# A change to a kernel

A Trainium2 kernel in Tile for eight cores. Each change is traced through the code before it is run; then its result is given, and at the end why.

## The inputs

From the reference program:

~~~python
D_MODEL = 1024
BATCH = 1
SEQ = 2048
DEPTH = 1
D_MIX = D_MODEL
A_HEADS = 4
A_HEAD_DIM = 128
A_WIDTH = A_HEADS * A_HEAD_DIM
SGU_CHUNK = 128
B_HEADS = 4
B_HEAD_V = 128
B_HEAD_K = 64
B_WIDTH_V = B_HEADS * B_HEAD_V
B_WIDTH_K = B_HEADS * B_HEAD_K
GATE_RANK = 16
GATE_TAU = 16.0
GLA_CHUNK = 64
OFF_U = 0
OFF_V = OFF_U + A_WIDTH
OFF_Q = OFF_V + A_WIDTH
OFF_K = OFF_Q + B_WIDTH_K
OFF_BV = OFF_K + B_WIDTH_K
OFF_G = OFF_BV + B_WIDTH_V
OFF_LR = OFF_G + B_WIDTH_V
D_IN = OFF_LR + GATE_RANK
D_FF = 2816
CONV_K = 3
EPS = 1e-6
kernel_name = "hybrid_sgu_gla_convffn_block"
_first_inputs = setup_float32
_narrow_inputs = setup_float32
~~~

The reference program's inputs, by name, type and shape, before any split over the cores:

~~~text
x: bfloat16 [1, 2048, 1024]
norm_mix_pre: bfloat16 [1, 1024]
w_in: bfloat16 [1, 1024, 2576]
sgu_ln_g: bfloat16 [1, 512]
sgu_ln_b: bfloat16 [1, 512]
sgu_w_s: bfloat16 [1, 4, 128, 128]
sgu_b: bfloat16 [1, 4, 128]
gla_w_gk: bfloat16 [1, 16, 256]
gla_b_gk: bfloat16 [1, 256]
gla_norm_g: bfloat16 [1, 128]
w_out: bfloat16 [1, 1024, 1024]
norm_mix_post: bfloat16 [1, 1024]
norm_ffn_pre: bfloat16 [1, 1024]
w_up: bfloat16 [1, 1024, 5632]
conv_w: bfloat16 [1, 3, 5632]
conv_b: bfloat16 [1, 5632]
w_down: bfloat16 [1, 2816, 1024]
norm_ffn_post: bfloat16 [1, 1024]
~~~

## The kernel

This version passes the check below. Parts that the changes do not touch are left out, as marked.

~~~python
import numpy as np
import concourse.bass as bass
import concourse.tile as tile
from concourse import mybir
from concourse.libnrt import (
    TRN2_NUM_CORES_PER_NODE,
    PhysicalAddress,
    get_dma_mask_from_physical,
    logical_to_physical_core_id,
)
BF = mybir.dt.bfloat16
F32 = mybir.dt.float32
I32 = mybir.dt.int32
ALU = mybir.AluOpType
AF = mybir.ActivationFunctionType
AX = mybir.AxisListType
ET = mybir.EngineType
NT = 2
P = 128
D = 1024
KO = 8
DFF = 2816
FT = 22
EPS = 1e-6
NW = 11
BIG = 1e18
NF = 3
def input_shard_spec():
    return {"x": (None, ("core_a", "core_b", "hbm"), None)}
def kernel(tc, ins, outs):
    nc = tc.nc
    PE, V, S, G, SY = nc.tensor, nc.vector, nc.scalar, nc.gpsimd, nc.sync
    groups = [list(range(8))]
    ins = {k: v[tuple([slice(None)] * len(v.shape))] for k, v in ins.items()}
    x_in = ins["x"][0]
    w_in = ins["w_in"][0].rearrange("(ko p) c -> p ko c", p=P)
# ... lines 37 to 48 left out
    with ExitStack() as es:
        cpool = es.enter_context(tc.sbuf_pool(name="const", bufs=1))
        wpool = es.enter_context(tc.sbuf_pool(name="w", bufs=NW))
        kpool = es.enter_context(tc.sbuf_pool(name="keep", bufs=1))
        pspool = es.enter_context(tc.psum_pool(name="ps", bufs=8))
        def ps(dt=F32, shape=(P, 512), nm="ps"):
            return pspool.tile(list(shape), dt, tag="ps", name=nm)
        es.enter_context(tc.manual_schedule(engines=None))
        x = kpool.tile([P, NT, D], BF, name="x")
        r0 = cpool.tile([16, P], BF, name="r0")
        wgk = cpool.tile([17, 256], BF, name="wgk")
        lrw = cpool.tile([P, KO, 16], BF, name="lrw")
        SY.dma_start(out=x[:, 0, :], in_=x_in[0:P, :])
        S.dma_start(out=r0[0:8, :], in_=ins["norm_mix_pre"][0].rearrange("(a b) -> a b", b=P))
        SY.dma_start(out=x[:, 1, :], in_=x_in[P:2 * P, :])
        S.dma_start(out=r0[8:16, :], in_=ins["norm_ffn_pre"][0].rearrange("(a b) -> a b", b=P))
        SY.dma_start(out=lrw[:], in_=w_in[:, :, 2560:2576])
# ... lines 66 to 74 left out
        wt = {}
        def load(i, after=None):
            kind, a = chunks[i]
            tl = wpool.tile([P, 4096], BF, tag="w", name=f"w{i}")
            dm = []
            if kind == "in":
                v = tl[:].rearrange("p (k c) -> p k c", k=8)
                n = 256 if i == 0 else 512
                for c in ((256, 0) if i == 0 else (0,)):
                    dm.append(SY.dma_start(out=v[:, :, c:c + n], in_=w_in[:, :, a + c:a + c + n]))
            elif kind == "out":
                v = tl[:].rearrange("p (k c) -> p k c", k=4)
                dm.append(SY.dma_start(out=v, in_=w_out[:, a:a + 4, :]))
            elif kind == "up":
                v = tl[:].rearrange("p (k h c) -> p k h c", k=8, h=2)
                for h in range(2):
                    dm.append(SY.dma_start(out=v[:, :, h, :],
                                           in_=w_up[:, :, h * DFF + a * 256:h * DFF + (a + 1) * 256]))
            else:
                n = min(4, FT - 4 * a)
                v = tl[:].rearrange("p (k c) -> p k c", k=4)
                dm.append(SY.dma_start(out=v[:, 0:n, :], in_=w_dn[:, 4 * a:4 * a + n, :]))
            wt[i] = v
            if after is not None:
                tc.add_manual_dep(dm[0].ins, after.ins.name,
                                  mybir.DependencyInfo(mybir.DependencyClass.Sync, mybir.DependencyReason.DATA),
                                  reason="the exchange goes ahead of this load")
        load(0)
        SY.dma_start(out=wgk[0:16, :], in_=ins["gla_w_gk"][0])
        SY.dma_start(out=wgk[16:17, :], in_=ins["gla_b_gk"])
        load(1)
        ws = cpool.tile([P, 4, P], BF, name="ws")
        SY.dma_start(out=ws[:], in_=ins["sgu_w_s"][0].rearrange("h t s -> t h s"))
        lng = cpool.tile([P, 512], BF, name="lng")
        SY.dma_start(out=lng[:], in_=ins["sgu_ln_g"].partition_broadcast(P))
        lnb = cpool.tile([P, 512], BF, name="lnb")
        SY.dma_start(out=lnb[:], in_=ins["sgu_ln_b"].partition_broadcast(P))
        load(2)
        pid = SY.partition_id()
        prev_s = cpool.tile([P, 24], F32, name="prev_s")
        SY.dma_start(out=prev_s[:], in_=prev_d[bass.ds(pid, 1), :, :].rearrange("o p f -> (o p) f"))
        load(3)
        bs = cpool.tile([1, 512], BF, name="bs")
        SY.dma_start(out=bs[:], in_=ins["sgu_b"].rearrange("o h t -> o (h t)"))
        gng = cpool.tile([1, P], BF, name="gng")
        SY.dma_start(out=gng[:], in_=ins["gla_norm_g"])
        cw = ins["conv_w"][0].rearrange("i (f c) -> i f c", c=P)
        r1 = cpool.tile([88, P], BF, name="r1")
        SY.dma_start(out=r1[:], in_=ins["conv_w"][0, 0:2, :].rearrange("i (f c) -> (i f) c", c=P))
        r2 = cpool.tile([88, P], BF, name="r2")
        SY.dma_start(out=r2[0:44, :], in_=cw[2])
        SY.dma_start(out=r2[44:88, :], in_=ins["conv_b"][0].rearrange("(f c) -> f c", c=P))
        load(4)
        epsc = cpool.tile([P, 1], F32, name="epsc")
        V.memset(epsc[:], EPS)
        ones_f = cpool.tile([P, P], BF, name="ones_f")
        V.memset(ones_f[:], 1.0)
        onesr = cpool.tile([P, P], F32, name="onesr")
        V.memset(onesr[:], 1.0)
        sp0 = cpool.tile([P, 1], F32, name="sp0")
        S.activation(sp0[:], epsc[:], AF.Softplus)
        ident = cpool.tile([P, P], BF, name="ident")
        G.affine_select(out=ident[:], in_=ones_f[:], pattern=[[-1, P]], compare_op=ALU.is_equal,
                        fill=0.0, base=0, channel_multiplier=1)
        nhalf = cpool.tile([P, 4], F32, name="nhalf")
        G.memset(nhalf[:], -0.5)
        lrT = cpool.tile([17, NT * P], BF, name="lrT")
        G.memset(lrT[:], 1.0)
        tri = cpool.tile([P, P], BF, name="tri")
        G.affine_select(out=tri[:], in_=ones_f[:], pattern=[[1, P]], compare_op=ALU.is_ge,
                        fill=0.0, base=0, channel_multiplier=-1)
        ea = es.enter_context(ExitStack())
        apool = ea.enter_context(tc.sbuf_pool(name="act", bufs=1))
        spool = ea.enter_context(tc.sbuf_pool(name="small", bufs=2))
        attnT = [apool.tile([P, 4, P], BF, name=f"attnT{t}") for t in range(NT)]
        uab = apool.tile([P, 2, 256], BF, name="uab")
        sinb = apool.tile([P, 2, 256], BF, name="sinb")
        rec = kpool.tile([P, 8, 130], I32, name="rec")
        recb = rec[:].bitcast(BF)
        hal = kpool.tile([P, 8, KO], I32, name="hal")
        ccx = es.enter_context(ExitStack())
        cc = ccx.enter_context(tc.collective(replica_groups=groups, shared_outs=[rec[:], hal[:]], sems=2))
        rsem, hsem = cc.sems
        def keep_warm(n, dst):
            for _ in range(n):
                PE.matmul(dst[:, 0:P], ones_f[:], ones_f[:], start=True, stop=True)
        gcol = cpool.tile([P, 16], F32, name="gcol")
        gpre = gcol[:, 0:8]
        gffn = gcol[:, 8:16]
        hT = apool.tile([P, KO, NT * P], BF, name="hT")
        msx = kpool.tile([P, NT], F32, name="msx")
        xtp = {}
        def x_transpose(t):
            for g, (lo, hi) in enumerate(((0, 5), (5, 8))):
                tp = ps(BF, (P, 1024), f"xT{t}{g}")
                xtp[t, g] = tp[:].rearrange("p (k c) -> p k c", k=8)
                for k in range(lo, hi):
                    PE.transpose(xtp[t, g][:, k, :], x[:, t, k * P:(k + 1) * P], ident[:])
        def x_sq(t):
            junk = spool.tile([P, D], BF, tag="junk", name=f"junk{t}", bufs=1)
            S.activation(junk[:], x[:, t, :], AF.Square, scale=1.0 / 32, accum_out=msx[:, t:t + 1])
# ... lines 176 to 191 left out
        msxe = kpool.tile([P, NT], F32, name="msxe")
        V.tensor_scalar(msxe[:], msx[:], EPS, None, ALU.add)
        msx4 = kpool.tile([P, NT], F32, name="msx4")
        V.tensor_scalar(msx4[:], msxe[:], 4.0, None, ALU.mult)
        rs = kpool.tile([P, NT], F32, name="rs")
        G.tensor_tensor(rs[:], msxe[:], nhalf[:, 0:NT], ALU.pow)
        dg = spool.tile([P, NT, P], F32, name="dg", bufs=1)
        for t in range(NT):
            V.tensor_scalar(dg[:, t, :], ident[:], rs[:, t:t + 1], None, ALU.mult)
        rsh = kpool.tile([P, NT], F32, name="rsh")
# ... lines 202 to 213 left out
        def qk(dst, m, off):
            for k in range(KO):
                PE.matmul(dst[:, m * 256:(m + 1) * 256], wqk[:, k, off + m * P:off + (m + 1) * P], hT[:, k, :],
                          start=k == 0, stop=k == KO - 1)
# ... lines 218 to 221 left out
        rsb = apool.tile([P, 256], F32, name="rsb")
# ... lines 223 to 229 left out
        gk = apool.tile([P, NT, 256], BF, name="gk")
        S.activation(gk[:].rearrange("p t f -> p (t f)"), pg[:], AF.Softplus, scale=-1.0)
        S.activation(sp0[:], gk[:, 0, 0:1], AF.Exp, scale=-1.0)
        kT = apool.tile([P, 4, P], BF, name="kT")
# ... lines 234 to 242 left out
        bT = apool.tile([P, 4, P], F32, name="bT")
        V.tensor_copy(bT[:].rearrange("p a i -> p (a i)"), pb[:])
        nb = apool.tile([P, 6], F32, name="nb")
# ... lines 246 to 248 left out
        ed = apool.tile([P, 6, P], BF, name="ed")
# ... lines 250 to 252 left out
        pd = apool.tile([P, 4], F32, name="pd")
        pay = apool.tile([P, 130], I32, name="pay")
# ... lines 255 to 258 left out
        qT = apool.tile([P, 4, P], BF, name="qT")
        V.scalar_tensor_tensor(qT[:].rearrange("p (m t) i -> p m (t i)", m=2),
                               pq[:].rearrange("p (m n) -> p m n", m=2), 0.125, rsb2, ALU.mult, ALU.mult)
        kdT = apool.tile([P, 6, P], BF, name="kdT")
# ... lines 263 to 266 left out
        for b in range(4):
            n = 32 * (b + 1)
            dk = spool.tile([P, 4, n], F32, tag=f"dk{b}", name=f"dk{b}", bufs=1)
            G.tensor_tensor(dk[:], bT[:, :, 0:n], cen[:, :, b, 15:16].to_broadcast([P, 4, n]), ALU.subtract)
            dks.append(dk)
        vb = apool.tile([P, NT, 512], BF, name="vb")
        pkd = ps(BF, (P, 1024), "pkd")
        kd = apool.tile([P, 6, P], BF, name="kd")
        def vb_mm(t):
            pv = ps(nm=f"pv{t}")
            for k in range(KO):
                PE.matmul(pv[:], hT[:, k, t * P:(t + 1) * P], wt[1][:, k, :], start=k == 0, stop=k == KO - 1)
            S.activation(vb[:, t, :], pv[:], AF.Copy, scale=rs[:, t:t + 1])
# ... lines 280 to 284 left out
        dq = apool.tile([P, 4, P], F32, name="dq")
# ... lines 286 to 288 left out
        eb = apool.tile([P, 4, P], BF, name="eb")
# ... lines 290 to 294 left out
        va = apool.tile([P, NT, 512], BF, name="va")
        pva = [None, None]
        def va_mm(t, lo, hi):
            if lo == 0:
                pva[t] = ps(nm=f"pva{t}")
            for k in range(lo, hi):
                PE.matmul(pva[t][:], hT[:, k, t * P:(t + 1) * P], wt[2][:, k, :], start=k == 0, stop=k == KO - 1)
        qi = apool.tile([P, 4, P], BF, name="qi")
        V.tensor_tensor(qi[:], qT[:], eb[:], ALU.mult)
        qg = apool.tile([P, 2, P], BF, name="qg")
        for m in range(2):
            G.tensor_scalar(qg[:, m, :], qi[:, 2 * m + 1, :], pd[:, 2 * m:2 * m + 1], None, ALU.mult)
        qc = apool.tile([P, 4, P], BF, name="qc")
        V.scalar_tensor_tensor(qc[:], dq[:], BIG, qT[:], ALU.min, ALU.mult)
        kc = [apool.tile([P, 4, 32 * (b + 1)], BF, name=f"kc{b}") for b in range(4)]
        def kc_op(b):
            V.scalar_tensor_tensor(kc[b][:], dks[b][:], BIG, kT[:, :, 0:32 * (b + 1)], ALU.min, ALU.mult)
# ... lines 312 to 322 left out
        def head_of(t_, s):
            return t_[s * 64:(s + 1) * 64, :].rearrange("p (m s v) -> p m s v", m=2, s=2)[:, :, s, :]
# ... lines 325 to 328 left out
        cc.wait_inc(rsem, 16, acquire=[rec[:]])
        load(5, after=sent1)
        load(6)
        load(7)
        gpost = cpool.tile([P, D], BF, name="gpost")
        SY.dma_start(out=gpost[:], in_=ins["norm_mix_post"].partition_broadcast(P))
        gfpost = cpool.tile([P, D], BF, name="gfpost")
        SY.dma_start(out=gfpost[:], in_=ins["norm_ffn_post"].partition_broadcast(P))
        for i in range(8, NW):
            load(i)
        S.activation(dks[3][:], dks[3][:], AF.Exp, scale=1.0 / 16)
        for s in range(2):
            S.activation(uab[s * 64:(s + 1) * 64, :, s * P:(s + 1) * P], head_of(pU, s), AF.Copy)
        S.activation(sp0[:], dks[3][:, 0, 0:1], AF.Gelu)
        for b in range(4):
            kc_op(b)
        cwT = cpool.tile([P, 2, 88], F32, name="cwT")
        pc = ps(BF, (P, 1024), "pc")
        for i, r in enumerate((r1, r2)):
            PE.transpose(pc[:, i * 88:(i + 1) * 88], r[:], ident[0:88, 0:88])
        PE.transpose(pc[:, 176:177], gng[:], ident[0:1, 0:1])
        V.tensor_copy(cwT[:].rearrange("p a f -> p (a f)"), pc[:, 0:176])
        gngc = cpool.tile([P, 1], F32, name="gngc")
        V.tensor_copy(gngc[:], pc[:, 176:177])
        pws = ps(BF, (P, 1024), "pws")
        wsT = cpool.tile([P, 4, P], BF, name="wsT")
        for h in range(4):
            PE.transpose(pws[:, h * P:(h + 1) * P], ws[:, h, :], ident[:])
        V.tensor_tensor(wsT[:], pws[:, 0:512].rearrange("p (h t) -> p h t", h=4),
                        tri[:].unsqueeze(1).to_broadcast([P, 4, P]), ALU.mult)
        vgs, vst = {}, {}
        def va_gelu(t):
            vgs[t] = spool.tile([P, 512], F32, tag="vg", name=f"vg{t}", bufs=3)
            vs = vst[t] = spool.tile([P, 4], F32, tag="vs", name=f"vs{t}")
            S.activation(vgs[t][:], pva[t][:], AF.Gelu, scale=rs[:, t:t + 1], accum_out=vs[:, 0:1])
            V.tensor_scalar(vs[:, 1:2], vs[:, 0:1], -1.0 / 512, None, ALU.mult)
            vj = spool.tile([P, 512], BF, tag="vj", name=f"vj{t}", bufs=1)
            S.activation(vj[:], vgs[t][:], AF.Square, bias=vs[:, 1:2], accum_out=vs[:, 2:3])
        def va_norm(t):
            vs = vst[t]
            V.tensor_scalar(vs[:, 2:3], vs[:, 2:3], 1.0 / 512, EPS, ALU.mult, ALU.add)
            G.tensor_tensor(vs[:, 3:4], vs[:, 2:3], nhalf[:, 0:1], ALU.pow)
        vos = {}
        def va_out(t):
            vs = vst[t]
            vn = spool.tile([P, 512], BF, tag="vn", name=f"vn{t}", bufs=2)
            V.tensor_scalar(vn[:], vgs[t][:], vs[:, 1:2], vs[:, 3:4], ALU.add, ALU.mult)
            vo = vos[t] = spool.tile([P, 512], BF, tag="vo", name=f"vo{t}", bufs=2)
            V.tensor_tensor(vo[:], vn[:], lng[:], ALU.mult)
        def va_add(t):
            V.tensor_tensor(va[:, t, :], vos[t][:], lnb[:], ALU.add)
        uT = apool.tile([P, NT, 4, P], BF, name="uT")
        pus, us = {}, {}
        def u_mm(t):
            pus[t] = ps(nm=f"puT{t}")
            for m in range(4):
                for k in range(KO):
                    PE.matmul(pus[t][:, m * P:(m + 1) * P], wt[3][:, k, m * P:(m + 1) * P],
                              hT[:, k, t * P:(t + 1) * P], start=k == 0, stop=k == KO - 1)
        def u_gelu(t):
            us[t] = spool.tile([P, 4, P], F32, tag="vg", name=f"us{t}", bufs=3)
            V.tensor_tensor(us[t][:], pus[t][:].rearrange("p (m i) -> p m i", m=4),
                            rsb[:, t * P:(t + 1) * P].unsqueeze(1).to_broadcast([P, 4, P]), ALU.mult)
            S.activation(uT[:, t, :, :], us[t][:], AF.Gelu)
        pavs = {}
        def attn_mm(t):
            pavs[t] = [ps(nm=f"pa{t}{s}")[:, 0:256].rearrange("p (m i) -> p m i", m=2) for s in range(2)]
            for b in range(4):
                n = 32 * (b + 1)
                for m in range(2):
                    for s in range(2):
                        pr = slice(s * 64, (s + 1) * 64)
                        PE.matmul(pavs[t][s][0:n, m, 32 * b:32 * b + 32], kc[b][pr, 2 * m + t, :],
                                  qc[pr, 2 * m + t, 32 * b:32 * b + 32], start=True, stop=True)
        def attn_mask(t, pieces=range(8)):
            av = attnT[t][:].rearrange("p (m s) i -> p m s i", s=2)
            for b, s in ((i // 2, i % 2) for i in pieces):
                    n = 32 * (b + 1)
                    V.tensor_tensor(av[0:n, :, s, 32 * b:32 * b + 32], pavs[t][s][0:n, :, 32 * b:32 * b + 32],
                                    tri[0:n, 32 * b:32 * b + 32].unsqueeze(1).to_broadcast([n, 2, 32]), ALU.mult)
        sg = apool.tile([P, NT, 512], BF, name="sg")
        pgos, ths = {}, {}
        def g_mm(t, lo, hi):
            if lo == 0:
                pgos[t] = ps(nm=f"pgo{t}")
            for k in range(lo, hi):
                PE.matmul(pgos[t][:], hT[:, k, t * P:(t + 1) * P], wt[4][:, k, :], start=k == 0, stop=k == KO - 1)
        def g_tanh(t):
            ths[t] = spool.tile([P, 512], F32, tag="vg", name=f"th{t}", bufs=3)
            S.activation(ths[t][:], pgos[t][:], AF.Tanh, scale=rsh[:, t:t + 1])
        def g_gate(t):
            V.scalar_tensor_tensor(sg[:, t, :], ths[t][:], 1.0, pgos[t][:], ALU.add, ALU.mult)
        oT = apool.tile([P, KO, NT * P], BF, name="oT")
        pzs, pos, orr, obs = {}, {}, {}, {}
        def z_mm(t):
            pz = pzs[t] = ps(nm=f"pz{t}")
            PE.matmul(pz[:], ones_f[0:1, :], bs[0:1, :], start=True, stop=False)
            for h in range(4):
                PE.matmul(pz[:, h * P:(h + 1) * P], va[:, t, h * P:(h + 1) * P], wsT[:, h, :], start=False, stop=h == 3)
        def z_out(t):
            V.tensor_tensor(oT[:, 0:4, t * P:(t + 1) * P], pzs[t][:].rearrange("p (h i) -> p h i", h=4),
                            uT[:, t, :, :], ALU.mult)
        def po_mm(t):
            po = pos[t] = ps(nm=f"po{t}")
            for h in range(4):
                PE.matmul(po[:, h * P:(h + 1) * P], attnT[t][:, h, :], vb[:, t, h * P:(h + 1) * P],
                          start=h == 0, stop=False)
            for m in range(2):
                dst = po[:, m * 256:(m + 1) * 256]
                if t == 1:
                    PE.matmul(dst, qi[:, 2 * m + 1, :], uab[:, m, :], start=False, stop=False)
                    PE.matmul(dst, qg[:, m, :], sinb[:, m, :], start=False, stop=m == 1)
                else:
                    PE.matmul(dst, qi[:, 2 * m, :], sinb[:, m, :], start=False, stop=m == 1)
        def po_norm(t):
            oss = spool.tile([P, 4], F32, tag="oss", name=f"oss{t}")
            for h in range(4):
                osq = spool.tile([P, P], BF, tag="osq", name=f"osq{t}{h}")
                S.activation(osq[:], pos[t][:, h * P:(h + 1) * P], AF.Square, scale=128 ** -0.5, accum_out=oss[:, h:h + 1])
            oa = spool.tile([P, 4], F32, tag="oa", name=f"oa{t}")
            orr[t] = spool.tile([P, 4], F32, tag="orr", name=f"orr{t}")
            V.tensor_scalar(oa[:], oss[:], EPS, msx4[:, t:t + 1], ALU.add, ALU.mult)
            G.tensor_tensor(orr[t][:], oa[:], nhalf[:], ALU.pow)
        def gla_ob(t):
            o1 = spool.tile([P, 512], BF, tag="o1", name=f"o1{t}")
            for h in range(4):
                S.activation(o1[:, h * P:(h + 1) * P], pos[t][:, h * P:(h + 1) * P], AF.Copy, scale=orr[t][:, h:h + 1])
            ob = obs[t] = spool.tile([P, 512], BF, tag="ob", name=f"ob{t}", bufs=2)
            V.tensor_tensor(ob[:], o1[:], sg[:, t, :], ALU.mult)
        pots = {}
        def pot_alloc(t):
            pots[t] = ps(BF, (P, 1024), f"pot{t}")
        def gla_tail(t):
            for h in range(4):
                PE.transpose(pots[t][:, h * P:(h + 1) * P], obs[t][:, h * P:(h + 1) * P], ident[:])
            for q in range(2):
                S.activation(oT[:, 4 + 2 * q:6 + 2 * q, t * P:(t + 1) * P],
                             pots[t][:, q * 256:(q + 1) * 256].rearrange("p (h i) -> p h i", h=2), AF.Copy, scale=gngc[:])
        x1 = kpool.tile([P, NT, D], F32, name="x1")
        m2 = kpool.tile([P, NT, D], BF, name="m2")
        h2T = kpool.tile([P, KO, 2 + NT * P], BF, name="h2T")
        pm = {0: [None, None], 1: [None, None]}
        def out_mm(t, half, n):
            if half == 0:
                pm[t][n] = ps(nm=f"pm{t}{n}")
            for k in range(4):
                PE.matmul(pm[t][n][:], oT[:, 4 * half + k, t * P:(t + 1) * P], wt[5 + half][:, k, n * 512:(n + 1) * 512],
                          start=half == 0 and k == 0, stop=half == 1 and k == 3)
        mn = [kpool.tile([P, 16], F32, name=f"mn{t}") for t in range(NT)]
        dgs = [[kpool.tile([P, P], BF, name=f"dg{t}{i}") for i in range(2)] for t in range(NT)]
        def mix_sq(t, n):
            jj = spool.tile([P, 512], BF, tag="jj", name=f"j{t}{n}", bufs=1)
            S.activation(jj[:], pm[t][n][:], AF.Square, scale=1.0 / 32, accum_out=mn[t][:, n:n + 1])
        def mix_r(t):
            a = mn[t]
            V.scalar_tensor_tensor(a[:, 2:3], a[:, 0:1], EPS, a[:, 1:2], ALU.add, ALU.add)
            G.tensor_tensor(a[:, 3:4], a[:, 2:3], nhalf[:, 0:1], ALU.pow)
        def mix_m2(t, n):
            c = slice(n * 512, (n + 1) * 512)
            V.tensor_tensor(m2[:, t, c], pm[t][n][:], gpost[:, c], ALU.mult)
            jj = spool.tile([P, 512], BF, tag="jd", name=f"jd{t}{n}", bufs=1)
            S.activation(jj[:], m2[:, t, c], AF.Square, scale=1.0 / 32, accum_out=mn[t][:, 5 + 2 * n:6 + 2 * n])
        def mix_c(t, n):
            c = slice(n * 512, (n + 1) * 512)
            jj = spool.tile([P, 512], BF, tag="jc", name=f"jc{t}{n}", bufs=1)
            V.scalar_tensor_tensor(jj[:], m2[:, t, c], 2.0 / D, x[:, t, c], ALU.mult, ALU.mult,
                                   accum_out=mn[t][:, 4 + 2 * n:5 + 2 * n])
        def mix_diag(t):
            a = mn[t]
            r = a[:, 3:4]
            V.tensor_tensor(a[:, 8:10], a[:, 4:6], a[:, 6:8], ALU.add)
            V.tensor_scalar(a[:, 10:11], a[:, 9:10], r, a[:, 8:9], ALU.mult, ALU.add)
            V.tensor_scalar(a[:, 11:12], a[:, 10:11], r, msxe[:, t:t + 1], ALU.mult, ALU.add)
            V.tensor_scalar(a[:, 13:14], a[:, 11:12], EPS, None, ALU.max)
            G.tensor_tensor(a[:, 12:13], a[:, 13:14], nhalf[:, 0:1], ALU.pow)
            V.tensor_scalar(dgs[t][0][:], ident[:], a[:, 12:13], None, ALU.mult)
            V.tensor_scalar(dgs[t][1][:], ident[:], a[:, 12:13], r, ALU.mult, ALU.mult)
        h2ps = {}
        def h2_mm(t):
            for g in range(2):
                tp = h2ps[t, g] = ps(nm=f"h2T{t}{g}")
                for k in range(4 * g, 4 * g + 4):
                    d = tp[:, (k % 4) * P:(k % 4 + 1) * P]
                    PE.matmul(d, x[:, t, k * P:(k + 1) * P], dgs[t][0][:], start=True, stop=False)
                    PE.matmul(d, m2[:, t, k * P:(k + 1) * P], dgs[t][1][:], start=False, stop=True)
        def h2_out(t):
            for k in range(4):
                S.activation(h2T[:, k, 2 + t * P:2 + (t + 1) * P], h2ps[t, 0][:, k * P:(k + 1) * P], AF.Copy,
                             scale=gcol[:, 8 + k:9 + k])
            V.tensor_tensor(h2T[:, 4:8, 2 + t * P:2 + (t + 1) * P], h2ps[t, 1][:].rearrange("p (k c) -> p k c", k=4),
                            gffn[:, 4:8].unsqueeze(2).to_broadcast([P, 4, P]), ALU.mult)
        va_gelu(1)
        va_mm(0, 0, 8)
# ... lines 522 to 525 left out
        decm = spool.tile([P, 2, 8], F32, name="decm")
        pvb = prev_s[:, 0:8].unsqueeze(1).to_broadcast([P, 2, 8])
        recd = rec[:].bitcast(F32)[:, :, 128:130]
        V.tensor_tensor(decm[:], recd.rearrange("p r m -> p m r"), pvb, ALU.mult)
        attn_mask(0, (0,))
        V.tensor_tensor(decm[:], decm[:], prev_s[:, 8:16].unsqueeze(1).to_broadcast([P, 2, 8]), ALU.add)
        suf = spool.tile([P, 2, 8], F32, name="suf")
        V.memset(suf[:, :, 7:8], 1.0)
        for m in range(2):
            V.tensor_tensor_scan(suf[:, m, 0:7][:, ::-1], decm[:, m, 1:8][:, ::-1], onesr[:, 0:7], 1.0, ALU.mult, ALU.mult)
        va_norm(1)
        swm = spool.tile([P, 2, 8], F32, name="swm")
        V.tensor_tensor(swm[:], suf[:], pvb, ALU.mult)
        sp_ = apool.tile([P, 7, P], F32, name="sp_")
        G.tensor_tensor(sp_[:], recb[:, 0:7, P:2 * P], swm[:, 1, 0:7].unsqueeze(2).to_broadcast([P, 7, P]), ALU.mult)
        G.tensor_tensor(sp_[:, 0:3, :], sp_[:, 0:3, :], sp_[:, 3:6, :], ALU.add)
        G.tensor_tensor(sp_[:, 0, :], sp_[:, 0, :], sp_[:, 6, :], ALU.add)
        G.tensor_tensor(sp_[:, 0, :], sp_[:, 0, :], sp_[:, 1, :], ALU.add)
        for s in range(2):
            pr = slice(s * 64, (s + 1) * 64)
            G.tensor_tensor(sinb[pr, 1, s * P:(s + 1) * P], sp_[pr, 0, :], sp_[pr, 2, :], ALU.add)
        sin = apool.tile([P, P], F32, name="sin")
        attn_mask(0, (1,))
        V.tensor_scalar(sin[:], recb[:, 0, 0:P], swm[:, 0, 0:1], None, ALU.mult)
        attn_mask(0, (2,))
        for r in range(1, 6):
            V.scalar_tensor_tensor(sin[:], recb[:, r, 0:P], swm[:, 0, r:r + 1], sin[:], ALU.mult, ALU.add)
            attn_mask(0, (r + 2,))
        for s in range(2):
            pr = slice(s * 64, (s + 1) * 64)
            V.scalar_tensor_tensor(sinb[pr, 0, s * P:(s + 1) * P], recb[pr, 6, 0:P], swm[pr, 0, 6:7], sin[pr, :],
                                   ALU.mult, ALU.add)
        u_mm(1)
        u_gelu(1)
        g_mm(1, 0, 8)
        g_tanh(1)
        po_mm(1)
        po_norm(1)
        va_out(1)
        va_add(1)
        va_norm(0)
        g_gate(1)
        u_mm(0)
        z_mm(1)
        z_out(1)
        u_gelu(0)
        gla_ob(1)
        va_out(0)
        va_add(0)
        po_mm(0)
        po_norm(0)
        g_mm(0, 0, 8)
        g_tanh(0)
        g_gate(0)
        out_mm(1, 0, 0)
        pot_alloc(1)
        gla_tail(1)
        out_mm(1, 0, 1)
        z_mm(0)
        z_out(0)
        gla_ob(0)
        out_mm(1, 1, 0)
        mix_sq(1, 0)
        mix_m2(1, 0)
        mix_c(1, 0)
        out_mm(1, 1, 1)
        mix_sq(1, 1)
        mix_r(1)
        mix_m2(1, 1)
        mix_c(1, 1)
        out_mm(0, 0, 0)
        pot_alloc(0)
        gla_tail(0)
        out_mm(0, 0, 1)
        mix_diag(1)
        out_mm(0, 1, 0)
        mix_sq(0, 0)
        mix_m2(0, 0)
        h2_mm(1)
        h2_out(1)
        out_mm(0, 1, 1)
        hp = kpool.tile([P, KO], I32, name="hp")
        V.tensor_copy(hp[:].bitcast(BF).rearrange("p (k c) -> p k c", k=KO), h2T[:, :, 2 * P:2 * P + 2])
        cc.remote_dma_broadcast_einops(hal[:], hp[:], remote_sem=hsem, repeat="R p f -> S p R f")
        sent2 = cc.last_trigger
        cc.wait_inc(hsem, 16, acquire=[hal[:]])
        ccx.close()
        load(NW, after=sent2)
        for i in range(NW + 1, NW + 7):
            load(i)
        mix_sq(0, 1)
        mix_r(0)
        mix_m2(0, 1)
        mix_c(0, 0)
        mix_c(0, 1)
        mix_diag(0)
        NN = NT * P
        pps = {}
        def up(f, lo, hi, first, last):
            c, o = 7 + f // 2, (f % 2) * P
            for h in range(2):
                if (f, h) not in pps:
                    pps[f, h] = ps(nm=f"up{f}_{h}")
                for k in range(KO):
                    PE.matmul(pps[f, h][:, lo:hi], wt[c][:, k, h, o:o + P], h2T[:, k, lo:hi],
                              start=first and k == 0, stop=last and k == KO - 1)
        for f in range(NF):
            up(f, 2 + P, 2 + NN, True, False)
        h2_mm(0)
        h2_out(0)
        S.activation(sp0[:], msxe[:, 0:1], AF.Gelu_apprx_tanh)
        halb = hal[:].bitcast(BF)
        ht = kpool.tile([P, 16, 8], F32, name="ht")
        V.tensor_tensor(ht[:], halb.rearrange("p r c -> p c r"), prev_s[:, 16:24].unsqueeze(1).to_broadcast([P, 16, 8]),
                        ALU.mult)
        hr = kpool.tile([P, 16], F32, name="hr")
        V.tensor_reduce(hr[:], ht[:], AX.X, ALU.add)
        V.tensor_copy(h2T[:, :, 0:2], hr[:].rearrange("p (k c) -> p k c", c=2))
        for t in (1, 0):
            G.tensor_scalar(x1[:, t, :], m2[:, t, :], mn[t][:, 3:4], None, ALU.mult)
            G.tensor_tensor(x1[:, t, :], x1[:, t, :], x[:, t, :], ALU.add)
        ea.close()
        apool = es.enter_context(tc.sbuf_pool(name="ffn", bufs=1, reuse_waits="tile"))
        spool = es.enter_context(tc.sbuf_pool(name="small2", bufs=3, reuse_waits="tile"))
        aT = apool.tile([P, FT, NN], BF, name="aT")
        fin = [apool.tile([P, 7, D], BF, name=f"fin{t}") for t in range(NT)]
        ge_in = {}
        def gate(f):
            res = ge_in.pop(f)
            ge = spool.tile([P, NN], BF, tag="ge", name=f"ge{f}", bufs=3)
            S.activation(ge[:], res[0][:], AF.Gelu_apprx_tanh)
            V.tensor_tensor(aT[:, f, :], ge[:], res[1][:], ALU.mult)
        for f in range(FT):
            res = []
            up(f, 0, 2 + (P if f < NF else NN), f >= NF, True)
            for h in range(2):
                col = h * FT + f
                pp = pps[f, h]
                y0 = spool.tile([P, NN], F32, tag="y0", name=f"y0_{f}_{h}", bufs=4)
                S.activation(y0[:], pp[:, 2:NN + 2], AF.Identity, bias=cwT[:, 1, 44 + col:45 + col],
                             scale=cwT[:, 1, col:col + 1])
                y1 = spool.tile([P, NN], F32, tag="y1", name=f"y1_{f}_{h}", bufs=4)
                V.scalar_tensor_tensor(y1[:], pp[:, 1:NN + 1], cwT[:, 0, 44 + col:45 + col], y0[:], ALU.mult, ALU.add)
                y2 = spool.tile([P, NN], BF, tag="y2", name=f"y2_{f}_{h}", bufs=6)
                V.scalar_tensor_tensor(y2[:], pp[:, 0:NN], cwT[:, 0, col:col + 1], y1[:], ALU.mult, ALU.add)
                res.append(y2)
            ge_in[f] = res
# ... lines 673 to 676 left out
        gate(FT - 1)
        cc = ccx.enter_context(tc.collective(replica_groups=groups, shared_outs=[f_[:] for f_ in fin], sems=8))
        outv = out.rearrange("(r t p) d -> t p r d", t=NT, p=P)
        arrivals = [[(0, list(range(1, 8)))], [(r, [r]) for r in (1, 3, 5, 4, 7, 2, 6)]]
        def gather_rank0(t, src):
            for arm in tc.SwitchCoreId([ET.Pool, ET.SP], n=2 * TRN2_NUM_CORES_PER_NODE):
                node = arm.node_id_4 & 1
                rank = arm.logical % 8
                base = arm.logical - rank
                def phys(r):
                    return logical_to_physical_core_id(base + r, node, trn_type="TRN2")
                dst = phys(0)
                if rank == 0:
                    SY.dma_start(out=outv[t][:, 0, :], in_=src[:])
                    cc.wait_entry_barrier(synchronizes=[fin[t][:]])
                    for sem, rs_ in arrivals[t]:
                        n = sum(bin(get_dma_mask_from_physical(phys(r), dst)).count("1") for r in rs_)
                        part = fin[t][:, rs_[0] - 1:rs_[-1], :]
                        cc.wait_inc(cc.sems[sem], n, acquire=[part])
                        SY.dma_start(out=outv[t][:, rs_[0]:rs_[-1] + 1, :], in_=part)
                else:
                    pa = PhysicalAddress.from_phys(dst)
                    cc.remote_dma(fin[t][:, rank - 1, :], src[:], remote_sem=cc.sems[[s for s, rs_ in arrivals[t] if rank in rs_][0]], pid=pa.pnc, routing_id=pa.rid,
                                  dma_engine_mask=get_dma_mask_from_physical(phys(rank), dst))
        def ffn_norm(t, pmt, ot):
            a = spool.tile([P, 4], F32, tag="na", name=f"fa{t}")
            m2 = spool.tile([P, D], F32, tag="m2", name=f"fm2{t}", bufs=2)
            for n in range(2):
                jj = spool.tile([P, 512], BF, tag="jj", name=f"fj{t}{n}", bufs=1)
                S.activation(jj[:], pmt[n][:], AF.Square, scale=1.0 / 32, accum_out=a[:, n:n + 1])
                if n == 1:
                    V.scalar_tensor_tensor(a[:, 2:3], a[:, 0:1], EPS, a[:, 1:2], ALU.add, ALU.add)
                    G.tensor_tensor(a[:, 3:4], a[:, 2:3], nhalf[:, 0:1], ALU.pow)
                V.tensor_tensor(m2[:, n * 512:(n + 1) * 512], pmt[n][:], gfpost[:, n * 512:(n + 1) * 512], ALU.mult)
            rr = a[:, 3:4]
            for c, e in ((slice(0, 512), V), (slice(512, 1024), V)):
                e.scalar_tensor_tensor(ot[:, c], m2[:, c], rr, x1[:, t, c], ALU.mult, ALU.add)
        for t in range(NT):
            pd_ = [ps(nm=f"pdn{t}{n}") for n in range(2)]
            for n in range(2):
                for f in range(FT):
                    PE.matmul(pd_[n][:], aT[:, f, t * P:(t + 1) * P], wt[18 + f // 4][:, f % 4, n * 512:(n + 1) * 512],
                              start=f == 0, stop=f == FT - 1)
            ot = apool.tile([P, D], BF, name=f"ot{t}")
            ffn_norm(t, pd_, ot)
            gather_rank0(t, ot)
        ccx.close()
~~~

## The check

Each version is built for the chip and then run in the instruction-level simulator with its race detector on. The run must end, and the outputs must be finite and agree with the reference within bounds. A version can fail by a data race, a semaphore race, a deadlock, NaN or inf, wrong values, a read of memory that it has not written, or a refusal by the build. The simulator fills memory that was never written with NaN and refuses most reads of bytes that still belong to an earlier tile. Tile gives a tile its slot at its first write; tiles of one tag take their slots in the order in which the code first writes them, while other ready work may be reordered; a deadlock over slots is found when the kernel is built. The race detector takes semaphore waits and drains, with what follows from them, as order. Queue order serves between TensorE's matmuls and transposes, except in the row-tile case below; on another engine it does not order a compute instruction's write after an earlier compute instruction's read, whatever the distance. It also counts as data races, when nothing orders them, two engines on one PSUM bank and 32-partition quadrant, reads included; two matmuls from different row tiles of one tiling mode into one bank and quadrant; and two Pool instructions in which different Q7 cores both read or both write the same 16 partitions, the cores being counted from each operand's start partition. A wait on an engine's compute instruction covers its earlier compute instructions. Most reads of SBUF or PSUM bytes last written under another tensor's name are refused, padding included.

## Change 1, to the kernel above

~~~diff
--- before.py
+++ after.py
@@ -25,6 +25,7 @@
 NW = 11
 BIG = 1e18
 NF = 3
+CS = ((0, 512), (512, 768), (768, 1024))
 def input_shard_spec():
     return {"x": (None, ("core_a", "core_b", "hbm"), None)}
 def kernel(tc, ins, outs):
@@ -359,15 +360,15 @@
         vgs, vst = {}, {}
         def va_gelu(t):
             vgs[t] = spool.tile([P, 512], F32, tag="vg", name=f"vg{t}", bufs=3)
-            vs = vst[t] = spool.tile([P, 4], F32, tag="vs", name=f"vs{t}")
+            vs = vst[t] = spool.tile([P, 5], F32, tag="vs", name=f"vs{t}")
             S.activation(vgs[t][:], pva[t][:], AF.Gelu, scale=rs[:, t:t + 1], accum_out=vs[:, 0:1])
+            V.tensor_scalar(vs[:, 4:5], vs[:, 0:1], -512 ** -1.5, None, ALU.mult)
             V.tensor_scalar(vs[:, 1:2], vs[:, 0:1], -1.0 / 512, None, ALU.mult)
             vj = spool.tile([P, 512], BF, tag="vj", name=f"vj{t}", bufs=1)
-            S.activation(vj[:], vgs[t][:], AF.Square, bias=vs[:, 1:2], accum_out=vs[:, 2:3])
+            S.activation(vj[:], vgs[t][:], AF.Square, bias=vs[:, 4:5], scale=512 ** -0.5, accum_out=vs[:, 2:3])
         def va_norm(t):
             vs = vst[t]
-            V.tensor_scalar(vs[:, 2:3], vs[:, 2:3], 1.0 / 512, EPS, ALU.mult, ALU.add)
-            G.tensor_tensor(vs[:, 3:4], vs[:, 2:3], nhalf[:, 0:1], ALU.pow)
+            G.tensor_scalar(vs[:, 3:4], vs[:, 2:3], EPS, -0.5, ALU.add, ALU.pow)
         vos = {}
         def va_out(t):
             vs = vst[t]
@@ -467,42 +468,50 @@
         x1 = kpool.tile([P, NT, D], F32, name="x1")
         m2 = kpool.tile([P, NT, D], BF, name="m2")
         h2T = kpool.tile([P, KO, 2 + NT * P], BF, name="h2T")
-        pm = {0: [None, None], 1: [None, None]}
+        pm = {0: [None] * 3, 1: [None] * 3}
         def out_mm(t, half, n):
+            lo, hi = CS[n]
             if half == 0:
-                pm[t][n] = ps(nm=f"pm{t}{n}")
+                pm[t][n] = ps(nm=f"pm{t}{n}")[:, 0:hi - lo]
             for k in range(4):
-                PE.matmul(pm[t][n][:], oT[:, 4 * half + k, t * P:(t + 1) * P], wt[5 + half][:, k, n * 512:(n + 1) * 512],
+                PE.matmul(pm[t][n], oT[:, 4 * half + k, t * P:(t + 1) * P], wt[5 + half][:, k, lo:hi],
                           start=half == 0 and k == 0, stop=half == 1 and k == 3)
         mn = [kpool.tile([P, 16], F32, name=f"mn{t}") for t in range(NT)]
         dgs = [[kpool.tile([P, P], BF, name=f"dg{t}{i}") for i in range(2)] for t in range(NT)]
         def mix_sq(t, n):
-            jj = spool.tile([P, 512], BF, tag="jj", name=f"j{t}{n}", bufs=1)
-            S.activation(jj[:], pm[t][n][:], AF.Square, scale=1.0 / 32, accum_out=mn[t][:, n:n + 1])
+            lo, hi = CS[n]
+            jj = spool.tile([P, hi - lo], BF, tag=f"jj{min(n, 1)}", name=f"j{t}{n}", bufs=1)
+            S.activation(jj[:], pm[t][n], AF.Square, scale=1.0 / 32, accum_out=mn[t][:, n:n + 1])
         def mix_r(t):
             a = mn[t]
-            V.scalar_tensor_tensor(a[:, 2:3], a[:, 0:1], EPS, a[:, 1:2], ALU.add, ALU.add)
-            G.tensor_tensor(a[:, 3:4], a[:, 2:3], nhalf[:, 0:1], ALU.pow)
+            V.scalar_tensor_tensor(a[:, 3:4], a[:, 0:1], EPS, a[:, 1:2], ALU.add, ALU.add)
+            G.tensor_scalar(a[:, 10:11], a[:, 2:3], a[:, 3:4], -0.5, ALU.add, ALU.pow)
         def mix_m2(t, n):
-            c = slice(n * 512, (n + 1) * 512)
-            V.tensor_tensor(m2[:, t, c], pm[t][n][:], gpost[:, c], ALU.mult)
-            jj = spool.tile([P, 512], BF, tag="jd", name=f"jd{t}{n}", bufs=1)
-            S.activation(jj[:], m2[:, t, c], AF.Square, scale=1.0 / 32, accum_out=mn[t][:, 5 + 2 * n:6 + 2 * n])
+            lo, hi = CS[n]
+            V.tensor_tensor(m2[:, t, lo:hi], pm[t][n], gpost[:, lo:hi], ALU.mult)
+        def mix_d(t, n):
+            lo, hi = CS[n]
+            jj = spool.tile([P, hi - lo], BF, tag=f"jd{min(n, 1)}", name=f"jd{t}{n}", bufs=1)
+            S.activation(jj[:], m2[:, t, lo:hi], AF.Square, scale=1.0 / 32, accum_out=mn[t][:, 5 + 2 * n:6 + 2 * n])
         def mix_c(t, n):
-            c = slice(n * 512, (n + 1) * 512)
-            jj = spool.tile([P, 512], BF, tag="jc", name=f"jc{t}{n}", bufs=1)
-            V.scalar_tensor_tensor(jj[:], m2[:, t, c], 2.0 / D, x[:, t, c], ALU.mult, ALU.mult,
+            lo, hi = CS[n]
+            jj = spool.tile([P, hi - lo], BF, tag=f"jc{min(n, 1)}", name=f"jc{t}{n}", bufs=1)
+            V.scalar_tensor_tensor(jj[:], m2[:, t, lo:hi], 2.0 / D, x[:, t, lo:hi], ALU.mult, ALU.mult,
                                    accum_out=mn[t][:, 4 + 2 * n:5 + 2 * n])
+        def mix_r2(t):
+            a = mn[t]
+            V.tensor_tensor(a[:, 11:12], a[:, 10:11], a[:, 10:11], ALU.mult)
         def mix_diag(t):
             a = mn[t]
-            r = a[:, 3:4]
-            V.tensor_tensor(a[:, 8:10], a[:, 4:6], a[:, 6:8], ALU.add)
-            V.tensor_scalar(a[:, 10:11], a[:, 9:10], r, a[:, 8:9], ALU.mult, ALU.add)
-            V.tensor_scalar(a[:, 11:12], a[:, 10:11], r, msxe[:, t:t + 1], ALU.mult, ALU.add)
-            V.tensor_scalar(a[:, 13:14], a[:, 11:12], EPS, None, ALU.max)
-            G.tensor_tensor(a[:, 12:13], a[:, 13:14], nhalf[:, 0:1], ALU.pow)
-            V.tensor_scalar(dgs[t][0][:], ident[:], a[:, 12:13], None, ALU.mult)
-            V.tensor_scalar(dgs[t][1][:], ident[:], a[:, 12:13], r, ALU.mult, ALU.mult)
+            r = a[:, 10:11]
+            jr = spool.tile([P, 3, 2], F32, tag="jr", name=f"jr{t}")
+            V.scalar_tensor_tensor(jr[:], a[:, 4:10].rearrange("p (n c) -> p n c", c=2), 1.0,
+                                   a[:, 10:12].unsqueeze(1).to_broadcast([P, 3, 2]), ALU.mult, ALU.mult,
+                                   accum_out=a[:, 12:13])
+            G.tensor_scalar(a[:, 13:14], a[:, 12:13], msxe[:, t:t + 1], EPS, ALU.add, ALU.max)
+            G.tensor_tensor(a[:, 14:15], a[:, 13:14], nhalf[:, 0:1], ALU.pow)
+            V.tensor_scalar(dgs[t][0][:], ident[:], a[:, 14:15], None, ALU.mult)
+            V.tensor_scalar(dgs[t][1][:], ident[:], a[:, 14:15], r, ALU.mult, ALU.mult)
         h2ps = {}
         def h2_mm(t):
             for g in range(2):
@@ -533,7 +542,6 @@
         V.memset(suf[:, :, 7:8], 1.0)
         for m in range(2):
             V.tensor_tensor_scan(suf[:, m, 0:7][:, ::-1], decm[:, m, 1:8][:, ::-1], onesr[:, 0:7], 1.0, ALU.mult, ALU.mult)
-        va_norm(1)
         swm = spool.tile([P, 2, 8], F32, name="swm")
         V.tensor_tensor(swm[:], suf[:], pvb, ALU.mult)
         sp_ = apool.tile([P, 7, P], F32, name="sp_")
@@ -544,6 +552,8 @@
         for s in range(2):
             pr = slice(s * 64, (s + 1) * 64)
             G.tensor_tensor(sinb[pr, 1, s * P:(s + 1) * P], sp_[pr, 0, :], sp_[pr, 2, :], ALU.add)
+        va_norm(1)
+        va_norm(0)
         sin = apool.tile([P, P], F32, name="sin")
         attn_mask(0, (1,))
         V.tensor_scalar(sin[:], recb[:, 0, 0:P], swm[:, 0, 0:1], None, ALU.mult)
@@ -556,47 +566,56 @@
             V.scalar_tensor_tensor(sinb[pr, 0, s * P:(s + 1) * P], recb[pr, 6, 0:P], swm[pr, 0, 6:7], sin[pr, :],
                                    ALU.mult, ALU.add)
         u_mm(1)
-        u_gelu(1)
         g_mm(1, 0, 8)
         g_tanh(1)
-        po_mm(1)
-        po_norm(1)
+        u_gelu(1)
         va_out(1)
         va_add(1)
-        va_norm(0)
         g_gate(1)
         u_mm(0)
         z_mm(1)
+        po_mm(1)
+        po_norm(1)
+        va_out(0)
+        va_add(0)
         z_out(1)
         u_gelu(0)
+        po_mm(0)
+        g_mm(0, 0, 8)
+        z_mm(0)
         gla_ob(1)
-        va_out(0)
-        va_add(0)
-        po_mm(0)
+        z_out(0)
         po_norm(0)
-        g_mm(0, 0, 8)
+        out_mm(1, 0, 0)
         g_tanh(0)
+        pot_alloc(1)
+        out_mm(1, 0, 1)
+        gla_tail(1)
         g_gate(0)
-        out_mm(1, 0, 0)
-        pot_alloc(1)
-        gla_tail(1)
-        out_mm(1, 0, 1)
-        z_mm(0)
-        z_out(0)
         gla_ob(0)
+        out_mm(1, 0, 2)
         out_mm(1, 1, 0)
         mix_sq(1, 0)
         mix_m2(1, 0)
-        mix_c(1, 0)
         out_mm(1, 1, 1)
         mix_sq(1, 1)
+        out_mm(1, 1, 2)
+        mix_m2(1, 1)
+        pot_alloc(0)
+        mix_sq(1, 2)
+        gla_tail(0)
+        mix_c(1, 0)
         mix_r(1)
-        mix_m2(1, 1)
+        mix_m2(1, 2)
+        mix_d(1, 0)
         mix_c(1, 1)
+        mix_d(1, 1)
+        mix_r2(1)
+        mix_d(1, 2)
+        mix_c(1, 2)
         out_mm(0, 0, 0)
-        pot_alloc(0)
-        gla_tail(0)
         out_mm(0, 0, 1)
+        out_mm(0, 0, 2)
         mix_diag(1)
         out_mm(0, 1, 0)
         mix_sq(0, 0)
@@ -604,6 +623,7 @@
         h2_mm(1)
         h2_out(1)
         out_mm(0, 1, 1)
+        out_mm(0, 1, 2)
         hp = kpool.tile([P, KO], I32, name="hp")
         V.tensor_copy(hp[:].bitcast(BF).rearrange("p (k c) -> p k c", k=KO), h2T[:, :, 2 * P:2 * P + 2])
         cc.remote_dma_broadcast_einops(hal[:], hp[:], remote_sem=hsem, repeat="R p f -> S p R f")
@@ -614,26 +634,30 @@
         for i in range(NW + 1, NW + 7):
             load(i)
         mix_sq(0, 1)
+        mix_m2(0, 1)
+        mix_sq(0, 2)
         mix_r(0)
-        mix_m2(0, 1)
+        mix_m2(0, 2)
+        mix_d(0, 0)
         mix_c(0, 0)
+        mix_d(0, 1)
         mix_c(0, 1)
+        mix_r2(0)
+        mix_d(0, 2)
+        mix_c(0, 2)
         mix_diag(0)
         NN = NT * P
         pps = {}
-        def up(f, lo, hi, first, last):
+        def up(f, lo, hi, first, last, halves=(0, 1)):
             c, o = 7 + f // 2, (f % 2) * P
-            for h in range(2):
+            for h in halves:
                 if (f, h) not in pps:
                     pps[f, h] = ps(nm=f"up{f}_{h}")
                 for k in range(KO):
                     PE.matmul(pps[f, h][:, lo:hi], wt[c][:, k, h, o:o + P], h2T[:, k, lo:hi],
                               start=first and k == 0, stop=last and k == KO - 1)
         for f in range(NF):
-            up(f, 2 + P, 2 + NN, True, False)
-        h2_mm(0)
-        h2_out(0)
-        S.activation(sp0[:], msxe[:, 0:1], AF.Gelu_apprx_tanh)
+            up(f, 2 + P, 2 + NN, True, False, (0, 1) if f < NF - 1 else (0,))
         halb = hal[:].bitcast(BF)
         ht = kpool.tile([P, 16, 8], F32, name="ht")
         V.tensor_tensor(ht[:], halb.rearrange("p r c -> p c r"), prev_s[:, 16:24].unsqueeze(1).to_broadcast([P, 16, 8]),
@@ -641,8 +665,12 @@
         hr = kpool.tile([P, 16], F32, name="hr")
         V.tensor_reduce(hr[:], ht[:], AX.X, ALU.add)
         V.tensor_copy(h2T[:, :, 0:2], hr[:].rearrange("p (k c) -> p k c", c=2))
+        h2_mm(0)
+        up(NF - 1, 2 + P, 2 + NN, True, False, (1,))
+        h2_out(0)
+        S.activation(sp0[:], msxe[:, 0:1], AF.Gelu_apprx_tanh)
         for t in (1, 0):
-            G.tensor_scalar(x1[:, t, :], m2[:, t, :], mn[t][:, 3:4], None, ALU.mult)
+            G.tensor_scalar(x1[:, t, :], m2[:, t, :], mn[t][:, 10:11], None, ALU.mult)
             G.tensor_tensor(x1[:, t, :], x1[:, t, :], x[:, t, :], ALU.add)
         ea.close()
         apool = es.enter_context(tc.sbuf_pool(name="ffn", bufs=1, reuse_waits="tile"))
@@ -677,9 +705,9 @@
         gate(FT - 1)
         cc = ccx.enter_context(tc.collective(replica_groups=groups, shared_outs=[f_[:] for f_ in fin], sems=8))
         outv = out.rearrange("(r t p) d -> t p r d", t=NT, p=P)
-        arrivals = [[(0, list(range(1, 8)))], [(r, [r]) for r in (1, 3, 5, 4, 7, 2, 6)]]
+        arrivals = [[(0, list(range(1, 8)))], [(r, [r]) for r in (1, 5, 4, 3, 2, 7, 6)]]
         def gather_rank0(t, src):
-            for arm in tc.SwitchCoreId([ET.Pool, ET.SP], n=2 * TRN2_NUM_CORES_PER_NODE):
+            for arm in tc.SwitchCoreId([ET.Pool, ET.SP, ET.Activation][:2 + t], n=2 * TRN2_NUM_CORES_PER_NODE):
                 node = arm.node_id_4 & 1
                 rank = arm.logical % 8
                 base = arm.logical - rank
@@ -689,33 +717,33 @@
                 if rank == 0:
                     SY.dma_start(out=outv[t][:, 0, :], in_=src[:])
                     cc.wait_entry_barrier(synchronizes=[fin[t][:]])
-                    for sem, rs_ in arrivals[t]:
+                    for i, (sem, rs_) in enumerate(arrivals[t]):
                         n = sum(bin(get_dma_mask_from_physical(phys(r), dst)).count("1") for r in rs_)
                         part = fin[t][:, rs_[0] - 1:rs_[-1], :]
                         cc.wait_inc(cc.sems[sem], n, acquire=[part])
-                        SY.dma_start(out=outv[t][:, rs_[0]:rs_[-1] + 1, :], in_=part)
+                        e = S if i % 2 else SY
+                        e.dma_start(out=outv[t][:, rs_[0]:rs_[-1] + 1, :], in_=part)
                 else:
                     pa = PhysicalAddress.from_phys(dst)
                     cc.remote_dma(fin[t][:, rank - 1, :], src[:], remote_sem=cc.sems[[s for s, rs_ in arrivals[t] if rank in rs_][0]], pid=pa.pnc, routing_id=pa.rid,
                                   dma_engine_mask=get_dma_mask_from_physical(phys(rank), dst))
         def ffn_norm(t, pmt, ot):
-            a = spool.tile([P, 4], F32, tag="na", name=f"fa{t}")
-            m2 = spool.tile([P, D], F32, tag="m2", name=f"fm2{t}", bufs=2)
-            for n in range(2):
-                jj = spool.tile([P, 512], BF, tag="jj", name=f"fj{t}{n}", bufs=1)
-                S.activation(jj[:], pmt[n][:], AF.Square, scale=1.0 / 32, accum_out=a[:, n:n + 1])
+            a = spool.tile([P, 8], F32, tag="na", name=f"fa{t}")
+            fm = spool.tile([P, D], F32, tag="m2", name=f"fm{t}", bufs=2)
+            for n, (lo, hi) in enumerate(CS):
+                jj = spool.tile([P, hi - lo], BF, tag="jj", name=f"fj{t}{n}", bufs=1)
+                S.activation(jj[:], pmt[n], AF.Square, scale=1.0 / 32, accum_out=a[:, n:n + 1])
                 if n == 1:
-                    V.scalar_tensor_tensor(a[:, 2:3], a[:, 0:1], EPS, a[:, 1:2], ALU.add, ALU.add)
-                    G.tensor_tensor(a[:, 3:4], a[:, 2:3], nhalf[:, 0:1], ALU.pow)
-                V.tensor_tensor(m2[:, n * 512:(n + 1) * 512], pmt[n][:], gfpost[:, n * 512:(n + 1) * 512], ALU.mult)
-            rr = a[:, 3:4]
-            for c, e in ((slice(0, 512), V), (slice(512, 1024), V)):
-                e.scalar_tensor_tensor(ot[:, c], m2[:, c], rr, x1[:, t, c], ALU.mult, ALU.add)
+                    V.scalar_tensor_tensor(a[:, 3:4], a[:, 0:1], EPS, a[:, 1:2], ALU.add, ALU.add)
+                V.tensor_tensor(fm[:, lo:hi], pmt[n], gfpost[:, lo:hi], ALU.mult)
+            G.tensor_scalar(a[:, 4:5], a[:, 2:3], a[:, 3:4], -0.5, ALU.add, ALU.pow)
+            for c in (slice(0, 512), slice(512, 1024)):
+                V.scalar_tensor_tensor(ot[:, c], fm[:, c], a[:, 4:5], x1[:, t, c], ALU.mult, ALU.add)
         for t in range(NT):
-            pd_ = [ps(nm=f"pdn{t}{n}") for n in range(2)]
-            for n in range(2):
+            pd_ = [ps(nm=f"pdn{t}{n}")[:, 0:hi - lo] for n, (lo, hi) in enumerate(CS)]
+            for n, (lo, hi) in enumerate(CS):
                 for f in range(FT):
-                    PE.matmul(pd_[n][:], aT[:, f, t * P:(t + 1) * P], wt[18 + f // 4][:, f % 4, n * 512:(n + 1) * 512],
+                    PE.matmul(pd_[n], aT[:, f, t * P:(t + 1) * P], wt[18 + f // 4][:, f % 4, lo:hi],
                               start=f == 0, stop=f == FT - 1)
             ot = apool.tile([P, D], BF, name=f"ot{t}")
             ffn_norm(t, pd_, ot)
~~~

### Trace

1. Hunks in order.
 - `CS` splits 1024 columns into 512, 256, 256.
 - `va_gelu`/`va_norm`: `vs` grows to 5 columns, the scale moves into the Square, and Pool does add and pow.
 - `out_mm`, `mix_*`: three `pm` banks per t, new `mn` columns, tags `jj0/1`, `jd0/1`, `jc0/1`, `jr`.
 - Call order: both `va_norm` calls come after the `sinb` loop; `g_tanh(1)` precedes `u_gelu(1)`; z, po, g and out are reshuffled.
 - `up` gains `halves`; `h2_mm(0)` comes after the halo arithmetic.
 - `x1` reads `mn` column 10.
 - Gather: Activation joins the t=1 switch, arrival order changes, stores alternate queues.
 - `ffn_norm`: `fm`, `a` of 8 columns, three PSUM tiles per t.

2. `va_gelu` values. The Square computes (v·512^-0.5 + b)², with b in column 4 = `-512 ** -1.5` times the sum. Python reads that as -(512^-1.5), so b = -mean·512^-0.5, and column 2 is the variance. `va_norm` forms (column 2 + EPS)^-0.5. Column 1 is still written before `va_out` reads it. The arithmetic agrees with the old code.

3. `mn` columns. `mix_sq` writes 0, 1, 2. `mix_r` writes 3 = c0+EPS+c1 on Vector, then 10 = (c2+c3)^-0.5 on Pool; all operands are SBUF. `mix_c` writes 4, 6, 8 and `mix_d` writes 5, 7, 9. `mix_r2` writes 11 = r². In `mix_diag`, `a[:, 4:10]` viewed (3,2) times (r, r²), summed, gives r·Σc + r²·Σd in 12. Then 13 adds `msxe` and floors at EPS, and 14 is the root. This equals the old (d·r+c)·r + msxe. `mix_r2(t)` and all three `mix_d`/`mix_c` precede `mix_diag(t)` for both t. The `x1` read of column 10 matches the rename.

4. PSUM tiles, eight slots, in first-write order: puT1, pgo1, puT0, pz1, po1, po0, pgo0, pz0, pm10, pm11, pot1, pm12, pot0, pm00, pm01, pm02, then two h2T1. The two `pavs[0]` tiles have their last readers in the `attn_mask(0, …)` calls above `u_mm(1)`. pm10 is the ninth: puT1 is freed by the Vector multiply in `u_gelu(1)`. pm11 can take pgo1 after `g_gate(1)`; pot1 and pm12 take puT0 and pz1, freed by `u_gelu(0)` and `z_out(1)`. `pot_alloc(1)` before `out_mm(1, 0, 1)` reserves nothing, since a slot comes at first write. pot0 needs po0, pgo0 or pz0, or others already drained. No release there needs a later PE result.

5. Around the second exchange: `up` opens f0 (2), f1 (2) and f2 half 0, five tiles, with three `pm0*`, total 8; h2T1 is drained by `h2_out(1)`. Then `h2_mm(0)` takes two slots that `mix_sq(0, n)`/`mix_m2(0, n)` free: 7. f2 half 1 makes 8. f3 needs h2T0 drained, which `h2_out(0)` does without later PE work. `h2_out(0)` now follows the halo operations on Vector; every core sends `hp` before consuming `hal`, so no cycle of cores appears.

6. Written bits. `up` over 130:258 starts with the first flag, and the later pass over 0:130 lacks it and finds clear bits; splitting halves leaves each bank with one such start. The Trainium skill's PSUM page says a `first_mm` clears the whole 2 KiB bank's bits, so sharing would matter, but each `pm` slice `[:, 0:hi - lo]` sits in its own bank. The `pm` readers are the ACT Square and the Vector multiply on one bank; Tile orders engine pairs per bank.

7. Tag `vg`, `bufs=3`. `va_gelu(1)` writes vg1. `va_gelu(0)` must stand in lines 522 to 525, which are left out, because `va_norm(0)` reads `vst[0]` and no printed call makes it. So vg1 and vg0 hold two slots. The old order gave us1 the third, and th1 followed after the ACT Gelu freed us1. Now `g_tanh(1)` writes th1 into the third slot, and `u_gelu(1)` writes us1 as the fourth.

8. Does us1 block for ever? vg1 is last read by `V.tensor_scalar(vn[:], vgs[t][:], …)` in `va_out(1)`, vg0 by `va_out(0)`, th1 by `g_gate(1)`. All three are Vector work written below us1's Vector write. If Vector is held strictly to code order, this is a certain cycle. The stated rule is narrower: only tiles of one tag keep their first-write order, and other ready work may be reordered. `va_out(1)` needs vg1 and `vs` columns 1 and 3, from `va_gelu(1)` and the Pool `va_norm(1)`, and a free `vn` slot; none depends on us1. It can go ahead and free vg1. `tc.manual_schedule(engines=None)` leaves doubt whether that freedom holds here, so this stays the main risk. us0 and th0 later find vg0 and th1 released.

9. Remaining reads. `z_mm(1)` follows `va_add(1)`, `z_mm(0)` follows `va_add(0)`, `po_mm` follows the `sinb` writes, and `gla_ob(1)` follows `g_gate(1)` and `po_norm(1)`. `gla_tail(0)` needs `gla_ob(0)`, whose Vector multiply is issued before it. `hp` reads h2T columns 256:258, written by `h2_out(1)`.

10. Gather. t=0 uses semaphore 0, and t=1 semaphores 1 to 7, one per rank, each waited once with its own count; the new order changes none. An ACT store reads `part` after `wait_inc(..., acquire=[part])`, and Activation is in the t=1 engine list. The `out` ranges are disjoint. ffn: column 3 = c0+EPS+c1, and column 4 adds c2 before pow; `fm` is fully written over 0:1024. Three banks per t, six in all, fit.

11. Space grows by roughly 1.5 KiB of scratch plus small tiles; the total cannot be formed from the printed lines.

12. Weighing: arithmetic, PSUM slots, semaphores and reads close. The riskiest access is us1's first write with three `vg` slots taken; `va_out(1)`'s independent read of vg1 closes it if Vector work may be reordered. A pass is the likelier forecast, with a build-time slot deadlock as the close alternative.

Verdict before the run: it passes the check (chance of passing: 56 in 100).

### Result

The version was refused by the build.

~~~text
AssertionError: tensor_scalar on nc.gpsimd: op0=add and op1=pow must each be one of bypass, add, subtract, mult, max, min, is_equal, is_gt, is_ge, is_le, is_lt, the Pool engine's TENSOR_SCALAR op set (neuron-cc: NCC_IXCG966 "Instruction engine check failed (Pool)"; a bit-vector op pair is a Vector-engine-only form there, NCC_IBIR766). not_equal and the bit-vector ops run on nc.vector.tensor_scalar; divide, pow, mod and abs_max on neither engine's tensor_scalar
~~~

## Trying a fix

The message refuses a Pool `tensor_scalar` whose op0 is add and op1 is pow; pow is in neither engine's `tensor_scalar` set. The change rewrote `va_norm` as `G.tensor_scalar(vs[:, 3:4], vs[:, 2:3], EPS, -0.5, ALU.add, ALU.pow)`, and `va_norm(1)` is the first printed call that reaches such a pair. The same pair stands in `mix_r` (column 10) and `ffn_norm` (column 4), so each would be refused in turn. The repair here keeps the sum on Pool and takes the root by an accepted form. `G.tensor_tensor` with `nhalf` and pow is that form: the passing kernel uses it, and `mix_diag` still does. Each pair becomes a lone add into the same destination column, then that power in place. The add and max pair in `mix_diag` is in the set and stays.

~~~diff
--- before.py
+++ after.py
@@ -369,5 +369,6 @@
         def va_norm(t):
             vs = vst[t]
-            G.tensor_scalar(vs[:, 3:4], vs[:, 2:3], EPS, -0.5, ALU.add, ALU.pow)
+            G.tensor_scalar(vs[:, 3:4], vs[:, 2:3], EPS, None, ALU.add)
+            G.tensor_tensor(vs[:, 3:4], vs[:, 3:4], nhalf[:, 0:1], ALU.pow)
         vos = {}
         def va_out(t):
@@ -486,5 +487,6 @@
             a = mn[t]
             V.scalar_tensor_tensor(a[:, 3:4], a[:, 0:1], EPS, a[:, 1:2], ALU.add, ALU.add)
-            G.tensor_scalar(a[:, 10:11], a[:, 2:3], a[:, 3:4], -0.5, ALU.add, ALU.pow)
+            G.tensor_scalar(a[:, 10:11], a[:, 2:3], a[:, 3:4], None, ALU.add)
+            G.tensor_tensor(a[:, 10:11], a[:, 10:11], nhalf[:, 0:1], ALU.pow)
         def mix_m2(t, n):
             lo, hi = CS[n]
@@ -737,5 +739,6 @@
                     V.scalar_tensor_tensor(a[:, 3:4], a[:, 0:1], EPS, a[:, 1:2], ALU.add, ALU.add)
                 V.tensor_tensor(fm[:, lo:hi], pmt[n], gfpost[:, lo:hi], ALU.mult)
-            G.tensor_scalar(a[:, 4:5], a[:, 2:3], a[:, 3:4], -0.5, ALU.add, ALU.pow)
+            G.tensor_scalar(a[:, 4:5], a[:, 2:3], a[:, 3:4], None, ALU.add)
+            G.tensor_tensor(a[:, 4:5], a[:, 4:5], nhalf[:, 0:1], ALU.pow)
             for c in (slice(0, 512), slice(512, 1024)):
                 V.scalar_tensor_tensor(ot[:, c], fm[:, c], a[:, 4:5], x1[:, t, c], ALU.mult, ALU.add)
~~~

All three refused pairs are gone, and both replacement forms already occur on Pool in the passing kernel. The values are unchanged, no tile or byte is added, and each in-place power follows its add with the same partitions on the same cores. The refusal came while the code was being traced, so it may hide a slot deadlock: `us1` is the fourth `vg` tile over three slots, and its Vector write stands above `va_out(1)` and `g_gate(1)`. That is the main risk. Chance of passing: 60 in 100.

The patched version deadlocked.

~~~text
concourse.bass_interp.DeadlockException: Deadlock detected!
Tile us1_633 (needed by I-634, InstTensorTensor from kernel.py::392) is waiting for a slot of tag 'vg' of pool 'small' (bufs=3); all of that tag's slots are held by th1_631, vg0_545, vg1_485.
If the tiles on a line above must be live at the same time, raise bufs= for their tag or give some of them another tag.
Core 0, ins I-635, InstActivation from kernel.py::394 deadlocked waiting for instruction I-634, InstTensorTensor from kernel.py::392 to complete in instruction I-635
Core 0, ins I-637, InstTensorScalarPtr from kernel.py::377 deadlocked waiting for instruction I-634, InstTensorTensor from kernel.py::392 to start in instruction I-637
Core 0, ins I-639, InstTensorTensor from kernel.py::379 deadlocked waiting for instruction I-637, InstTensorScalarPtr from kernel.py::377 to complete in instruction I-639
[cut]
~~~

### A second try, on top of the first

The first fault is gone: the kernel builds its `tensor_scalar` calls, and a slot deadlock that they hid now shows. I-634 is the Vector multiply that first writes `us1`; `th1`, `vg0` and `vg1` hold all three `vg` slots. I-637 is the `vn` operation of `va_out(1)`, the last reader of `vg1`, and it waits for I-634 to start. So Vector is held to code order here. Steps 7 and 8 named this cycle. The change set it off by putting `g_tanh(1)` above `u_gelu(1)`: formerly `us1` took the third slot, and its own Gelu freed it for `th1`. This repair frees a slot before `us1`. Placing `va_out(1)` above `u_gelu(1)` frees `vg1`, keeps the early tanh and needs no space, which `bufs=4` would.

~~~diff
--- before.py
+++ after.py
@@ -571,6 +571,6 @@
         g_mm(1, 0, 8)
         g_tanh(1)
+        va_out(1)
         u_gelu(1)
-        va_out(1)
         va_add(1)
         g_gate(1)
~~~

`va_out(1)` needs `vg1`, `vs` columns 1 and 3 from `va_gelu(1)` and `va_norm(1)`, and `lng`, none of them behind `us1`, so `vg1` is freed first. Later `us0` comes after `g_gate(1)` and `va_out(0)`, and `th0` after those too, so slots are free even in strict code order. The eight PSUM slots, counted in that order, also close. What remains is a fault in later parts the runs have not shown: the Activation arm of the gather, or a race. Chance of passing: 80 in 100.

The patched version passed the check.

The pass confirms both patches together; neither was shown to pass alone, and the patched version was not run on a chip. They cure the refusal and the slot deadlock for the check. The add-and-power fusion is given up at three places, and `us1` now waits behind `va_out(1)`. The first forecast's "both replacement forms already occur on Pool" is too wide: the printed Pool `tensor_scalar` calls there use only `mult`.

## Why change 1 failed

Two rules decide the case. By the message, a Pool `tensor_scalar` takes only ops of its own set, and `pow` is outside it. In its printed lines the kernel before the change formed every power as a `G.tensor_tensor` against `nhalf`, which is a different instruction.

The second rule is Tile's. A tile gets its slot at its first write, and when all slots of its tag are held, that write waits until one of the tiles in them is released after its last use. The second run shows Vector held to code order under this kernel's `manual_schedule`. A slot must therefore come free by work that depends neither on the waiting write nor on what stands below it on its engine. Before the change, `us1` had a free third slot, and the Gelu that released it stood above `g_tanh(1)`, so `th1` did not wait on later Vector work.

On a chip. The build refuses this version, so no program exists and nothing reaches a chip.

The trace in hindsight. Steps 2, 3 and 10 accepted the power on Pool without checking the op. Step 2 passed "(column 2 + EPS)^-0.5" on arithmetic alone. Step 3 closed the `mix_r` line with "all operands are SBUF", which tests the memory and not the op, and step 10 accepted "column 4 adds c2 before pow". The printed kernel gave a warning: it keeps `nhalf`, a tile filled with -0.5, for its Pool powers, while its printed Pool `tensor_scalar` calls use only `mult`. That made the pair a new form to question; the full op list appears only in the message.

Step 7 counted the `vg` slots rightly, and step 8 drew the right cycle for strict Vector order. Its "It can go ahead and free vg1" is the false part: it leaned on "other ready work may be reordered", although it had named `tc.manual_schedule(engines=None)` as a doubt. The second run settles that doubt against the reordering, and the patched version passes with `va_out(1)` above `u_gelu(1)`. Step 12 therefore ranked a real fault as riskiest, missed the one that the build meets first, and took the wrong side on the other.

To carry over. When a change moves an op into another instruction or onto another engine, check each op against that instruction's own set on that engine, apart from the arithmetic and the memory of the operands. When a change reorders first writes of a tag under `manual_schedule`, require that each waiting write can get a slot whose release depends neither on that write nor on work below it on its engine; the releasing work may run on another engine.
